# A change to a kernel

A Trainium2 kernel in raw Bass. Each change is traced through the code before it is run; then its result is given, and at the end why.

## The inputs

From the reference program:

~~~python
D_MODEL = 1024
BATCH = 1
SEQ = 256
DEPTH = 4
N_MIXERS = 3
HEAD_DIM = 64
PLE_DIM = 256
D_FF = 4 * D_MODEL
NORM_EPS = 1e-6
NEG_INF = -1e30
Q_BLOCK = 128
REL_BUCKETS = 32
REL_MAX_DIST = 128
REL_HEADS = D_MODEL // HEAD_DIM
DA_HEADS = D_MODEL // (2 * HEAD_DIM)
DA_IN = 3 * D_MODEL
NSA_HEADS = D_MODEL // HEAD_DIM
NSA_KV_GROUPS = 4
NSA_GROUP_SIZE = NSA_HEADS // NSA_KV_GROUPS
NSA_CMP_LEN = 32
NSA_CMP_STRIDE = 16
NSA_CMP_HIDDEN = 256
NSA_SEL_LEN = 64
NSA_TOP_N = 16
NSA_WINDOW = 512
NSA_Q_CHUNK = 64
NSA_FORCE_SCORE = 1e4
NSA_KV_DIM = NSA_KV_GROUPS * HEAD_DIM
NSA_IN = NSA_HEADS * HEAD_DIM + 6 * NSA_KV_DIM + 3 * NSA_HEADS
FOX_HEADS = D_MODEL // HEAD_DIM
FOX_IN = 3 * D_MODEL + FOX_HEADS
N_DA = (DEPTH + 2) // 3
N_NSA = (DEPTH + 1) // 3
N_FOX = DEPTH // 3
DEPTH_2 = 2
D_FF_2 = 2816
SSD_EXPAND = 2
SSD_D_INNER = SSD_EXPAND * D_MODEL
SSD_HEAD_DIM = 64
SSD_HEADS = SSD_D_INNER // SSD_HEAD_DIM
SSD_GROUPS = 4
SSD_HPG = SSD_HEADS // SSD_GROUPS
def setup_inputs(seed=0):
    out = dict(first_inputs(seed))
    for name, value in second_inputs(seed + 1).items():
        if name != "x":
            out[name + "_2"] = value
    return out
def setup_inputs(seed=0):
    import zlib
    import numpy as np
    out = dict(_drawn_inputs(seed))
    spreads = {}
    factors = {'da_subln': 2.905,
     'ln_ffn1_2': 8.0,
     'ln_mix_2': 7.162,
     'conv_b_2': 30.361,
     'd_skip_2': 28.112,
     'ssd_norm_2': 39.371,
     'q_lora_norm_2': 8.0,
     'kv_lora_norm_2': 8.0,
     'q_norm_2': 8.0,
     'k_norm_2': 8.0,
     'ln_ffn2_2': 8.0}
    for name, (base, spread) in spreads.items():
        noise = np.random.default_rng([zlib.crc32(name.encode()), seed]).standard_normal(out[name].shape)
        drawn = base * np.exp(spread * noise) if base else spread * noise
        out[name] = __import__('jax').numpy.asarray(drawn.astype(out[name].dtype))
    for name, factor in factors.items():
        out[name] = (out[name] * factor).astype(out[name].dtype)
    return out
~~~

## The kernel

This version passes the check below. Parts that the changes do not touch are left out, as marked.

~~~python
import math
from contextlib import ExitStack, contextmanager
import numpy as np
import concourse.bass as bass
from concourse import mybir
from concourse.alu_op_type import AluOpType as ALU
F32 = mybir.dt.float32
F32R = mybir.dt.float32r
I32 = mybir.dt.int32
ACT = mybir.ActivationFunctionType
AX = mybir.AxisListType
P = 128
# ... lines 13 to 15 left out
DC = D // P
# ... lines 17 to 32 left out
        self.eng, self.n, self.per, self.i, self.last = eng, {}, {}, None, None
# ... lines 34 to 36 left out
        self.last = s
# ... lines 38 to 111 left out
def build(nc, d, out, stop=None):
    ctx = ExitStack()
    with ctx:
# ... lines 115 to 122 left out
        ah, al = ahl[:, :, 0, :], ahl[:, :, 1, :]
# ... lines 124 to 140 left out
        s_md = sem("s_md")
# ... lines 142 to 248 left out
        bank = lambda b: ps[:, b, :].rearrange("p (g t) -> p g t", g=2)
# ... lines 250 to 268 left out
        def sp_wide(E, w, cols, kc=DC):
# ... lines 270 to 283 left out
        def sp_glu(E, w13, w2, between=None):
# ... lines 285 to 295 left out
        def act_hi(E):
            n = E.m
            if n >= len(sizes):
                return
            E.m += 1
            if n >= NS:
                E.eng.wait_ge(*read[n - NS])
            slot = n % NS
            E.eng.wait_ge(s_raw[slot], landed[n])
            nc.scalar.activation(wh[:, slot, 0:sizes[n]], raw[:, slot, 0:sizes[n]], ACT.Copy).then_inc(s_hi, E.adds(s_hi))
        def dve_lo(E):
            n = E.m
            if n >= len(sizes):
                return
            E.m += 1
            slot = n % NS
            E.eng.wait_ge(s_hi, n + 1)
            nc.vector.tensor_tensor(wl[:, slot, 0:sizes[n]], raw[:, slot, 0:sizes[n]], wh[:, slot, 0:sizes[n]].bitcast(F32), ALU.subtract).then_inc(s_lo, E.adds(s_lo))
# ... lines 314 to 321 left out
        def mm3(o, wa, wb, xa, xb, start, stop):
            nc.tensor.matmul(o, wa, xa, start=start, stop=False)
            nc.tensor.matmul(o, wa, xb, start=False, stop=False)
            return nc.tensor.matmul(o, wb, xa, start=False, stop=stop)
        def pe_T(E, xa, xb, b0, s, cols=S, kc=DC, k0=0, first=True, final=True, width=S, between=None):
            n, a, b = pe_block(E, cols, kc)
            nm = cols // P
            for m in range(nm):
                o = ps[:, b0 + m // 2, (m % 2) * S:(m % 2) * S + width]
                c = slice(m * P, (m + 1) * P)
                for k in range(kc):
                    last = mm3(o, a[:, k, c], b[:, k, c], xa[:, k0 + k], xb[:, k0 + k], first and k == 0 and m % 2 == 0, final and k == kc - 1 and m % 2 == 1)
                if m == nm - 1:
                    ends(E, n, last, s)
                elif m % 2 and final:
                    last.then_inc(s, E.adds(s))
                if between is not None:
                    between(m)
        def mm2(o, wa, wb, k, start, stop):
            both = ahl[:, k].rearrange("p a t -> p (a t)")
            if stop:
                nc.tensor.matmul(o[:, 0:S], wb, ah[:, k], start=False, stop=False)
                return nc.tensor.matmul(o, wa, both, start=False, stop=True)
            nc.tensor.matmul(o, wa, both, start=start, stop=False)
            return nc.tensor.matmul(o[:, 0:S], wb, ah[:, k], start=False, stop=False)
        def pe_wide(E, b0, s, between=None):
# ... lines 348 to 356 left out
        def dve_halves(E, b0, dst):
            E.eng.wait_ge(s_md, E.next(s_md))
# ... lines 359 to 362 left out
        def pe_pair(E, b0, s, after=None, xa=ah, xb=al, first=True, final=True):
            n0, a0, l0 = pe_block(E, S, DC)
            n1, a1, l1 = pe_block(E, S, DC)
            for k in range(DC):
                E.eng.wait_ge(s_ol, E.next(s_ol))
                for j, n, a, b in ((0, n0, a0, l0), (1, n1, a1, l1)):
                    for m in range(2):
                        c = slice(m * P, (m + 1) * P)
                        last = mm3(bank(b0 + j)[:, m, :], a[:, k, c], b[:, k, c], xa[:, k], xb[:, k],
                                   first and k == 0 and m == 0, final and k == DC - 1 and m == 1)
                    if k == DC - 1:
                        ends(E, n, last, s)
                if after is not None:
                    after(k)
        def pe_rows(E, xa, xb, out, s, cols=512, kcs=(4, 4)):
            k0 = 0
            for i, kc in enumerate(kcs):
                n, a, b = pe_block(E, cols, kc)
                final = i == len(kcs) - 1
                for q in range(NT):
                    for k in range(kc):
                        t = slice(q * P, (q + 1) * P)
                        last = mm3(out(q), xa[:, k0 + k, t], xb[:, k0 + k, t], a[:, k, :], b[:, k, :], k0 + k == 0, final and k == kc - 1)
# ... lines 386 to 389 left out
        def act_copy(E, dsts, b0):
            for n, dst in enumerate(dsts):
                E.eng.wait_ge(s_mm, E.next(s_mm))
                nc.scalar.activation(dst, bank(b0 + n) if len(dst.shape) == 3 else ps[:, b0 + n, :], ACT.Copy).then_inc(s_ev, E.adds(s_ev))
                act_hi(E)
        def pe_sums(E, pair, pairs, b, at=0):
# ... lines 396 to 429 left out
        def act_square(E, pair, src, s=s_sq):
# ... lines 431 to 441 left out
        def act_normed(E, nch, b, oh, mid=0, hi=0):
            act_std(E, nch, b)
            for _ in range(mid):
# ... lines 445 to 448 left out
            for _ in range(hi):
                act_hi(E)
        def dve_normed(E, src, gcol, nch, b, oh, ol, mid=0, lo=0):
            dve_rstd(E)
            for _ in range(mid):
                dve_lo(E)
            E.eng.wait_ge(s_rb, E.next(s_rb))
            def low(c):
                E.eng.wait_ge(s_oh, E.next(s_oh))
                nc.vector.tensor_tensor(ol[:, c, :], tn[:, c, :], oh[:, c, :].bitcast(F32), ALU.subtract).then_inc(s_ol, E.adds(s_ol))
            for c in range(nch):
                nc.vector.scalar_tensor_tensor(out=tn[:, c, :], in0=src[:, c, :], scalar=gcol(c), in1=ps[:, b, 0:S],
                                               op0=ALU.mult, op1=ALU.mult).then_inc(s_un, E.adds(s_un))
                if c:
                    low(c - 1)
            low(nch - 1)
            for _ in range(lo):
                dve_lo(E)
        def act_scaled(E, gcol, squares=True, his=()):
            for c in range(DC):
                if c in his:
                    for _ in range(his[c]):
                        act_hi(E)
                E.eng.wait_ge(s_x, E.next(s_x))
                if gcol is None:
                    nc.scalar.activation(ah[:, c, :], xT[:, c, :], ACT.Copy).then_inc(s_oh, E.adds(s_oh))
                else:
                    nc.scalar.activation(ah[:, c, :], xT[:, c, :], ACT.Copy, scale=gcol(c)).then_inc(s_oh, E.adds(s_oh))
                if squares and c % 2:
                    act_square(E, c // 2, xT[:, c - 1:c + 1, :], s_qd if c < 6 else s_sq)
        def dve_scaled(E, gcol, c):
            E.eng.wait_ge(s_oh, E.next(s_oh))
            if gcol is None:
                nc.vector.tensor_tensor(al[:, c, :], xT[:, c, :], ah[:, c, :].bitcast(F32), ALU.subtract).then_inc(s_ol, E.adds(s_ol))
            else:
                nc.vector.scalar_tensor_tensor(out=al[:, c, :], in0=xT[:, c, :], scalar=gcol(c), in1=ah[:, c, :].bitcast(F32),
                                               op0=ALU.mult, op1=ALU.subtract).then_inc(s_ol, E.adds(s_ol))
        def act_post(E, gcol, squares, ahead, added):
            for b in range(4):
                E.eng.wait_ge(s_mm, E.next(s_mm))
                act_square(E, b, bank(4 + b), s_qd if b < added else s_sq)
                nc.scalar.activation(yT[:, 2 * b:2 * b + 2, :], bank(4 + b), ACT.Copy).then_inc(s_yv, E.adds(s_yv))
# ... lines 491 to 511 left out
        def pe_outs(E, xa, xb):
            pe_pair(E, 4, s_mm, xa=xa, xb=xb)
            pe_T(E, xa, xb, 6, s_mm)
            pe_T(E, xa, xb, 7, s_mm)
# ... lines 516 to 521 left out
        def pe_down(E, u, n, s, after=None):
# ... lines 523 to 535 left out
        def pe_mlp(E):
            back, hs0 = E.n.get(s_hr, 0), E.n.get(s_hs, 0)
            def h(u, between=None):
# ... lines 539 to 542 left out
                pe_wide(E, 2 - 2 * (u % 2), s_md, between)
            def spread():
                pe_spread(E, 7, s_rs)
            pe_pair(E, 0, s_md)
# ... lines 547 to 575 left out
        def dve_mlp(E):
            dve_rstd(E)
            E.eng.wait_ge(s_st, E.next(s_st))
            for u in range(N_MLP):
                if u < 2:
                    E.eng.wait_ge(s_md, E.next(s_md))
                else:
                    dve_halves(E, 2 - 2 * (u % 2), rr[:, u % 2])
                nc.vector.scalar_tensor_tensor(out=rr[:, u % 2], in0=bank(u) if u < 2 else rr[:, u % 2], scalar=0.0, in1=st[:, :].unsqueeze(1).to_broadcast([P, 2, S]),
# ... lines 585 to 594 left out
                nc.vector.tensor_tensor(hl[:, u % 4], rr[:, u % 2], hh[:, u % 4].bitcast(F32), ALU.subtract).then_inc(s_hl, E.adds(s_hl))
# ... lines 596 to 601 left out
        def pe_p_rows(E):
            E.eng.wait_ge(s_p, E.next(s_p, 16))
            for c in range(2):
                for q in range(NT):
                    last = nc.tensor.transpose(bank(0)[:, c, q * P:(q + 1) * P], prow[:, q, c * P:(c + 1) * P], ident[:, :])
            last.then_inc(s_pt0, E.adds(s_pt0))
        def act_p_rows(E):
            E.eng.wait_ge(s_pt0, E.next(s_pt0))
            nc.scalar.activation(pT[:, :, :], bank(0), ACT.Copy).then_inc(s_pth, E.adds(s_pth))
        def dve_p_rows(E):
            E.eng.wait_ge(s_pth, E.next(s_pth))
            nc.vector.tensor_tensor(pTl[:, :, :], bank(0), pT[:, :, :].bitcast(F32), ALU.subtract).then_inc(s_ptl, E.adds(s_ptl))
        def pe_ple(E, normed):
            E.eng.wait_ge(s_ptl, E.next(s_ptl))
            n, a, b = pe_block(E, D, 2)
            for m in range(DC):
# ... lines 618 to 622 left out
                if m == DC - 1:
                    ends(E, n, last, s_md)
                elif m % 2:
                    last.then_inc(s_md, E.adds(s_md))
                if m == 0:
                    pe_spread(E, 3, s_rb)
            pe_pair(E, 0, s_mm)
            E.skip(s_sg, 4)
            pe_T(E, ah, al, 2, s_mm)
            if normed:
                pe_sums(E, 0, 4, 0)
            pe_T(E, ah, al, 3, s_mm)
# ... lines 635 to 638 left out
        def act_ple(E, normed):
            act_hi(E)
            def gate(j):
                E.eng.wait_ge(s_mm, E.next(s_mm))
                nc.scalar.activation(sg[:, 2 * j:2 * j + 2, :], bank(j), ACT.Tanh, scale=0.5).then_inc(s_sg, E.adds(s_sg))
# ... lines 644 to 647 left out
            gate(0)
            gate(1)
# ... lines 650 to 653 left out
            gate(2)
            act_hi(E)
            square(2)
            gate(3)
            square(3)
        def dve_ple(E, gcol=None):
            dve_lo(E)
            def add(j):
                w = sg[:, 2 * j:2 * j + 2, :]
                E.eng.wait_ge(s_md, E.next(s_md))
                E.eng.wait_ge(s_sg, E.next(s_sg))
                nc.vector.scalar_tensor_tensor(out=w, in0=w, scalar=1.0, in1=bank(4 + j), op0=ALU.add, op1=ALU.mult).then_inc(s_d, E.adds(s_d))
# ... lines 666 to 684 left out
        def pe_glu(E, s_up):
            base, tgs, hs0 = E.n.get(s_hr, 0), E.n.get(s_tg, 0), E.n.get(s_hs, 0)
            def h(u, between=None):
                if u >= 2:
                    E.eng.wait_ge(s_hs, hs0 + 2 * u - 3)
                pe_wide(E, 2, s_md, between)
# ... lines 691 to 695 left out
                pe_wide(E, 0, s_md)
            def spread():
                pe_spread(E, 7, s_rs)
            pe_pair(E, 0, s_md)
# ... lines 700 to 724 left out
        def dve_glu(E):
# ... lines 726 to 728 left out
            for u in range(N_GLU):
# ... lines 730 to 733 left out
                else:
                    E.eng.wait_ge(s_md, E.next(s_md))
                nc.vector.tensor_tensor(g, g if u else bank(0), rstd, ALU.mult).then_inc(s_tg, E.adds(s_tg))
                if u == 0:
                    E.eng.wait_ge(s_md, E.next(s_md))
                    nc.vector.tensor_tensor(v, bank(1), rstd, ALU.mult).then_inc(s_hr, E.adds(s_hr))
# ... lines 740 to 752 left out
                nc.vector.tensor_tensor(hl[:, u % 4], g, hh[:, u % 4].bitcast(F32), ALU.subtract).then_inc(s_hl, E.adds(s_hl))
                if u:
                    dve_lo(E)
        def dve_added(E, scale, gcol=None, los=(0, 0, 0, 1), s=s_x):
            for b in range(4):
                x = xT[:, 2 * b:2 * b + 2, :]
                E.eng.wait_ge(s_md, E.next(s_md))
                nc.vector.scalar_tensor_tensor(out=x, in0=bank(4 + b), scalar=scale, in1=x, op0=ALU.mult, op1=ALU.add).then_inc(s, E.adds(s, 2))
# ... lines 761 to 766 left out
                for _ in range(los[b]):
# ... lines 768 to 776 left out
        def pe_attention(E, n, score, value, wide, last=None):
# ... lines 778 to 819 left out
        def pe_strip(E, kind, b, m, blk):
# ... lines 821 to 823 left out
            for k in range(DC):
                if kind == "v":
                    last = mm3(o, ah[:, k, c], al[:, k, c], wa[:, k, :], wb[:, k, :], m == 0 and k == 0, m == 1 and k == DC - 1)
                else:
                    last = mm3(o, wa[:, k, c], wb[:, k, c], ah[:, k], al[:, k], m == 0 and k == 0, m == 1 and k == DC - 1)
            if m:
                ends(E, n, last, s_mm)
        def act_strip(E, kind, i, b):
            E.eng.wait_ge(s_mm, E.next(s_mm))
            dst = vv[:, :, S * i:S * i + S] if kind == "v" else qk[:, 2 * i:2 * i + 2, "qk".index(kind), :]
            nc.scalar.activation(dst, bank(b), ACT.Copy).then_inc(s_ev, E.adds(s_ev))
# ... lines 835 to 842 left out
        def pe_attention_strips(E, score, value, wide, ev, scd, last=None):
# ... lines 844 to 890 left out
        def act_attention(E, n, squares=False, strips=False):
# ... lines 892 to 926 left out
        def dve_attention(E, n, kind, scale, table, wide=64, strips=False):
# ... lines 928 to 975 left out
            for j in range(n):
# ... lines 977 to 983 left out
                if strips:
                    for _ in AHEAD[j - 1] if j else FIRST[3:]:
# ... lines 986 to 1001 left out
        def pe_turn(E, src, ready, step=0):
# ... lines 1003 to 1020 left out
        def act_turn(E, scale=1.0, oh=None):
            oh = ah if oh is None else oh
            for b in range(4):
                E.eng.wait_ge(s_tp, E.next(s_tp))
                for c in (2 * b, 2 * b + 1):
                    sc = scale(c) if callable(scale) else scale
                    last = nc.scalar.activation(oh[:, c, :], bank(b)[:, c % 2, :], ACT.Copy, scale=sc)
                last.then_inc(s_uh, E.adds(s_uh))
        def dve_turn(E, scale=1.0, oh=None, ol=None):
            oh, ol = (ah, al) if oh is None else (oh, ol)
            for b in range(4):
                E.eng.wait_ge(s_uh, E.next(s_uh))
                for c in (2 * b, 2 * b + 1):
                    sc = scale(c) if callable(scale) else scale
                    last = nc.vector.scalar_tensor_tensor(out=ol[:, c, :], in0=bank(b)[:, c % 2, :], scalar=sc, in1=oh[:, c, :].bitcast(F32),
                                                          op0=ALU.mult, op1=ALU.subtract)
# ... lines 1037 to 1096 left out
        def act_flip(E, half):
            for b in range(4):
                at = 8 * half + 2 * b
                E.eng.wait_ge(s_tp, E.next(s_tp))
                last = nc.scalar.activation(bias[:, at:at + 2, :], bank(2 + b), ACT.Copy)
# ... lines 1102 to 1121 left out
        def act_start(E):
            for b in range(4):
                E.eng.wait_ge(s_tp, E.next(s_tp))
                act_square(E, b, bank(b))
                nc.scalar.activation(xT[:, 2 * b:2 * b + 2, :], bank(b), ACT.Copy).then_inc(s_ev, E.adds(s_ev))
# ... lines 1127 to 1145 left out
        def dve_lam_end(E):
            E.eng.wait_ge(s_mixa, E.next(s_mixa, 2))
            for n, layer in enumerate(DA_L):
                nc.vector.tensor_scalar(lamn[:, n:n + 1], lsum[:, n, 1:2], lsum[:, n, 0:1], -LAM_INIT[layer], ALU.subtract, ALU.add).then_inc(s_d, E.adds(s_d))
# ... lines 1150 to 1152 left out
        def sp_qkv(E, w, between=None, narrow=None):
# ... lines 1154 to 1167 left out
        def pe_da(E, layer):
            ev, scd = E.n.get(s_ev, 0), E.n.get(s_scd, 0)
            score = pe_scores_heads(lambda j: qk[:, j, 1, :])
            pe_pair(E, 0, s_mm)
# ... lines 1172 to 1226 left out
        def pe_narrow(E, cols, kc, xa, xb, b, s):
# ... lines 1228 to 1230 left out
            for k in range(kc):
                c = slice(k * cols, k * cols + P)
                last = mm3(ps[:, b, 0:S], wh[:, n % NS, c], wl[:, n % NS, c], xa[:, k], xb[:, k], k == 0, k == kc - 1)
            ends(E, n, last, s)
        def pe_fox(E):
            ev, scd = E.n.get(s_ev, 0) + 1, E.n.get(s_scd, 0)
            score = pe_scores_heads(lambda j: qk[:, j, 1, :], True)
            pe_pair(E, 0, s_mm)
            pe_narrow(E, 16, 8, ah, al, 2, s_mm)
# ... lines 1240 to 1266 left out
        def dve_fox(E):
# ... lines 1268 to 1274 left out
            for _ in range(3):
# ... lines 1276 to 1280 left out
            nc.vector.tensor_tensor(fm[h, :], fm[h, :], fn[h, :], ALU.subtract).then_inc(s_d, E.adds(s_d))
# ... lines 1282 to 1289 left out
            for at in (32, 96):
                last = nc.vector.tensor_tensor(fcl[at:at + H64, :], fc[h, :], fcl[h, :].bitcast(F32), ALU.subtract)
# ... lines 1292 to 1326 left out
        def pe_nsa(E):
            ev = E.n.get(s_ev, 0)
            pe_pair(E, 0, s_mm)
            pe_rows(E, ah, al, lambda q: ps[:, 2, 64 * q:64 * q + 48], s_mm, cols=48, kcs=(8,))
            for j in range(4):
                pe_T(E, ah, al, 4 + j, s_mm)
# ... lines 1333 to 1340 left out
            pe_T(E, ah, al, 3, s_mm)
# ... lines 1342 to 1352 left out
            pe_T(E, ah, al, 4, s_mm)
# ... lines 1354 to 1369 left out
            pe_rows(E, ah, al, lambda q: ps[:, 3 + q, :], s_mm)
# ... lines 1371 to 1454 left out
        def dve_nsa(E):
            for _ in range(3):
# ... lines 1457 to 1460 left out
            for v in range(2):
# ... lines 1462 to 1468 left out
                nc.vector.tensor_tensor(gal[v], gat, gah[v].bitcast(F32), ALU.subtract).then_inc(s_op, E.adds(s_op))
                E.eng.wait_ge(s_op, E.sofar(s_op))
            for _ in range(8):
# ... lines 1472 to 1503 left out
            nc.vector.tensor_tensor(p15, p15, cmx[:, :].unsqueeze(2).to_broadcast([P, 32, NCMP]), ALU.subtract).then_inc(s_mix, E.adds(s_mix))
# ... lines 1505 to 1559 left out
        bh, bl = view(ar_r, 0, [P, DC, S]), view(ar_r, 2048, [P, DC, S])
# ... lines 1561 to 1621 left out
        def act_turnq(E, layer, u):
# ... lines 1623 to 1625 left out
            for i, b in enumerate(TB[u % 2]):
                E.eng.wait_ge(s_tp, E.next(s_tp))
                for c in range(2):
                    last = nc.scalar.activation(bhq[u % 2][:, 2 * i + c, :], bank(b)[:, c, :], ACT.Copy, scale=norm(4 * u + 2 * i + c))
                last.then_inc(s_uh, E.adds(s_uh))
        def dve_turnq(E, layer, u):
            norm = gg("ssd_norm_2", layer, 16)
            for i, b in enumerate(TB[u % 2]):
                E.eng.wait_ge(s_uh, E.next(s_uh))
                for c in range(2):
                    last = nc.vector.scalar_tensor_tensor(out=blq[u % 2][:, 2 * i + c, :], in0=bank(b)[:, c, :], scalar=norm(4 * u + 2 * i + c),
                                                          in1=bhq[u % 2][:, 2 * i + c, :].bitcast(F32), op0=ALU.mult, op1=ALU.subtract)
                last.then_inc(s_ol, E.adds(s_ol, 2))
        def pe_ssd(E, layer):
# ... lines 1640 to 1658 left out
            def z_half(i):
                n, a, b = pe_block(E, 512, 4)
                for q in range(NT):
                    for k in range(4):
                        t = slice(q * P, (q + 1) * P)
                        last = mm3(ps[:, q, :], ah[:, 4 * i + k, t], al[:, 4 * i + k, t], a[:, k, :], b[:, k, :], i == 0 and k == 0, i == 1 and k == 3)
# ... lines 1665 to 1688 left out
            pe_pair(E, 0, s_mm)
            pe_narrow(E, 32, 8, ah, al, 7, s_mm)
            for i in range(2, 12):
                if i >= 4:
                    E.eng.wait_ge(s_cin, cin0 + i - 3)
                pe_T(E, ah, al, i % 4, s_mm)
# ... lines 1695 to 1701 left out
            for g in range(4):
# ... lines 1703 to 1724 left out
                if g < 3:
                    pe_T(E, ah, al, 4, s_mm)
                else:
                    pe_narrow(E, 64, 8, ah, al, 4, s_mm)
# ... lines 1729 to 1748 left out
            for u in range(4):
                for b in range(2):
# ... lines 1751 to 1753 left out
                    for k in range(4):
                        if b == 0:
                            E.eng.wait_ge(s_ol, E.next(s_ol))
                        for m in range(4):
# ... lines 1758 to 1760 left out
                            if u == 3 and k == 3 and m == 1:
                                last.then_inc(s_md, E.adds(s_md))
                    ends(E, n, last, s_md if u == 3 else s_wd)
# ... lines 1764 to 1785 left out
        def act_ssd(E, layer):
# ... lines 1787 to 1797 left out
            for i in range(13):
                if i < 12:
                    src = bank(i % 4)
# ... lines 1801 to 1852 left out
            for g in range(4):
# ... lines 1854 to 1873 left out
                src, dst = (bank(4), (ckT, cqT[:, 0:2], cqT[:, 2:4])[g]) if g < 3 else (ps[0:64, 4, 0:S], krT[0:64, :])
# ... lines 1875 to 1898 left out
            nc.scalar.activation(rk[:, :, :], bank(3), ACT.Copy)
# ... lines 1900 to 1907 left out
        def dve_latent(E, src, gcol, r, nch, at, oh, ol):
            def low(c):
                E.eng.wait_ge(s_oh, E.next(s_oh))
                nc.vector.tensor_tensor(ol[:, c, :], tn[:, at + c, :], oh[:, c, :].bitcast(F32), ALU.subtract).then_inc(s_ol, E.adds(s_ol))
            for c in range(nch):
                nc.vector.scalar_tensor_tensor(out=tn[:, at + c, :], in0=src[:, c, :], scalar=gcol(c), in1=r, op0=ALU.mult, op1=ALU.mult).then_inc(s_un, E.adds(s_un))
                if c:
                    low(c - 1)
            low(nch - 1)
# ... lines 1917 to 2077 left out
        def pe_mla(E, layer):
# ... lines 2079 to 2096 left out
            for b in range(4):
                E.eng.wait_ge(s_ev, ev + 4 + b + 1)
                pe_T(E, ah, al, b, s_mm)
# ... lines 2100 to 2104 left out
            E.eng.wait_ge(s_sg, sg + 2)
            ev += 8
            for b in range(2):
                for j in (2 * b, 2 * b + 1):
                    for q in range(NT):
                        last = nc.tensor.transpose(ps[:, b, (j % 2) * S + q * P:(j % 2) * S + (q + 1) * P],
                                                   rb[:, q, 2 * j:2 * j + 2, :].rearrange("p h n -> p (h n)"), ident[:, :])
                last.then_inc(s_tp, E.adds(s_tp))
            for b in range(4):
                E.eng.wait_ge(s_gd, eight + b + 1)
                for h in (2 * b, 2 * b + 1):
                    for q in range(NT):
                        last = nc.tensor.transpose(ps[:, 4 + b, (h % 2) * S + q * P:(h % 2) * S + (q + 1) * P], rows[:, q, h, :], ident[:, :])
                last.then_inc(s_tp, E.adds(s_tp))
            E.eng.wait_ge(s_sg, sg + 4)
            pe_rows(E, cqh, cql, lambda q: ps[:, 2 + q, :], s_mm, kcs=(4,))
            E.eng.wait_ge(s_ev, ev + 2)
            pe_T(E, cqh, cql, 0, s_mm, cols=512, kc=4)
            E.eng.wait_ge(s_ev, ev + 4)
            pe_T(E, cqh, cql, 4, s_mm, cols=512, kc=4)
            E.eng.wait_ge(s_ev, ev + 6)
            E.eng.wait_ge(s_qc, qc + 3)
            for b, at in ((0, 3), (1, 6)):
                for j in (2 * b, 2 * b + 1):
                    for q in range(NT):
                        last = nc.tensor.transpose(ps[:, at, (j % 2) * S + q * P:(j % 2) * S + (q + 1) * P],
                                                   rb[:, q, 2 * j:2 * j + 2, :].rearrange("p h n -> p (h n)"), ident[:, :])
                last.then_inc(s_tp, E.adds(s_tp))
            E.eng.wait_ge(s_sq, E.next(s_sq, 4))
            for q in range(NT):
                for h in range(8):
                    last = nc.tensor.matmul(ps[:, 2, 8 * q + h:8 * q + h + 1], sqn[:, h, q * P:(q + 1) * P], ones[:, 0:1], start=q == 0 and h == 0, stop=q == 1 and h == 7)
            last.then_inc(s_qc, 1)
            E.skip(s_ev, 12)
            scd, e, pc, od, sg = (E.n.get(s, 0) for s in (s_scd, s_e, s_pc, s_od, s_sg))
            def scores(j):
                if j >= 2:
                    E.eng.wait_ge(s_scd, scd + j - 1)
                for c in range(2):
                    for q, (a, b) in enumerate(COLS):
                        mm = score_mla(j, c, slice(q * P, (q + 1) * P), slice(0, b - a), ps[:, 2 * (j % 2) + c, a:b])
                mm.then_inc(s_sc, E.adds(s_sc))
            def turn(j):
                E.eng.wait_ge(s_e, e + j + 1)
                for c in range(2):
                    for t in range(3):
                        mm = nc.tensor.transpose(ps[:, 4 + c, t * P:(t + 1) * P], scb[:, j % 2, c, t * P:(t + 1) * P], ident[:, :])
                mm.then_inc(s_pt, E.adds(s_pt))
            def values(j):
                E.eng.wait_ge(s_pc, pc + j + 1)
                if j:
                    E.eng.wait_ge(s_od, od + j)
                for c in range(2):
                    o = ps[:, 6, c * S:(c + 1) * S]
                    nc.tensor.matmul(o[:, 0:P], ptb[0][:, c, 0:P], vm[:, 0, j, c, :], start=True, stop=True)
                    nc.tensor.matmul(o[:, P:S], ptb[0][:, c, P:2 * P], vm[:, 0, j, c, :], start=True, stop=False)
                    mm = nc.tensor.matmul(o[:, P:S], ptb[0][:, c, 2 * P:], vm[:, 1, j, c, :], start=False, stop=True)
                mm.then_inc(s_o, E.adds(s_o))
            def gate(j):
                if j:
                    E.eng.wait_ge(s_sg, sg + j)
                pe_T(E, ah, al, 7, s_mm)
            gate(0)
            E.eng.wait_ge(s_ev, E.sofar(s_ev))
            scores(0)
            E.eng.wait_ge(s_qc, qc + 5)
            scores(1)
            gate(1)
            turn(0)
            scores(2)
            values(0)
            turn(1)
            scores(3)
            values(1)
            gate(2)
# ... lines 2180 to 2198 stand in the diff
            pe_T(E, bh, bl, 7, s_md)
        def act_mla(E, layer, gcol):
            kc, qc, eight = 5 * layer, 6 * layer, 8 * layer
            for b in range(2):
                for q in range(NT):
                    for n in range(2):
                        E.eng.wait_ge(s_mm, E.next(s_mm))
                        src = ps[:, 2 * q + n, :].rearrange("p (h a n) -> p h a n", h=2, a=2)
                        j = 2 * b + n
                        nc.scalar.activation(ksq[:, q, 2 * j:2 * j + 2, :], src[:, :, 0, :], ACT.Square)
                        last = nc.scalar.activation(rows[:, q, 2 * j:2 * j + 2, :], src[:, :, 0, :], ACT.Copy)
                        if q and n:
                            last.then_inc(s_kc, 1)
                        nc.scalar.activation(vm[:, q, j], src[:, :, 1, :], ACT.Copy).then_inc(s_ev, E.adds(s_ev))
                act_hi(E)
            E.eng.wait_ge(s_kc, kc + 3)
            nc.scalar.activation(kn[:, :, :], kn[:, :, :], ACT.Sqrt, scale=1.0 / 192, bias=epsc).then_inc(s_kc, 1)
            for b in range(4):
                if b >= 2:
                    E.eng.wait_ge(s_gd, eight + b - 1)
                E.eng.wait_ge(s_mm, E.next(s_mm))
                nc.scalar.activation(ge1[:, b % 2], bank(b), ACT.Tanh, scale=0.5).then_inc(s_sg, E.adds(s_sg))
                act_hi(E)
            for b in range(2):
                E.eng.wait_ge(s_tp, E.next(s_tp))
                nc.scalar.activation(qkr[:, 2 * b:2 * b + 2, 1, :], bank(b), ACT.Copy).then_inc(s_ev, E.adds(s_ev))
            for b in range(4):
                E.eng.wait_ge(s_tp, E.next(s_tp))
                nc.scalar.activation(qkn[:, 2 * b:2 * b + 2, 1, :], bank(4 + b), ACT.Copy, scale=gqk).then_inc(s_ev, E.adds(s_ev))
            E.eng.wait_ge(s_gd, eight + 4)
            for q in range(NT):
                E.eng.wait_ge(s_mm, E.next(s_mm))
                nc.scalar.activation(qrsq[:, q], ps[:, 2 + q, :].rearrange("p (h n) -> p h n", n=64), ACT.Square).then_inc(s_qc, 1)
            act_hi(E)
            for b, at in enumerate((0, 1, 4, 5)):
                E.eng.wait_ge(s_mm, E.next(s_mm))
                nc.scalar.activation(sqn[:, 2 * b:2 * b + 2, :], bank(at), ACT.Square).then_inc(s_sq, E.adds(s_sq))
                nc.scalar.activation(qkn[:, 2 * b:2 * b + 2, 0, :], bank(at), ACT.Copy).then_inc(s_ev, E.adds(s_ev))
                if b % 2:
                    act_hi(E)
            for b, at in ((0, 3), (1, 6)):
                E.eng.wait_ge(s_tp, E.next(s_tp))
                nc.scalar.activation(qkr[:, 2 * b:2 * b + 2, 0, :], bank(at), ACT.Copy).then_inc(s_ev, E.adds(s_ev))
            E.eng.wait_ge(s_qc, qc + 5)
            nc.scalar.activation(rq[:, :], rq[:, :], ACT.Sqrt, bias=e192).then_inc(s_qc, 1)
            def gate(b):
                E.eng.wait_ge(s_mm, E.next(s_mm))
                nc.scalar.activation(ge2[b][:, :, :], bank(7), ACT.Tanh, scale=0.5).then_inc(s_sg, E.adds(s_sg))
                act_hi(E)
            def exps(j):
                E.eng.wait_ge(s_mx, E.next(s_mx))
                for c in range(2):
                    for q, (a, b) in enumerate(COLS):
                        x = scb[:, j % 2, c, a:b]
                        act = nc.scalar.activation(x, x, ACT.Exp, bias=nm[:, j % 2, c, q:q + 1], accum_out=sums[:, j % 3, c, q:q + 1])
                act.then_inc(s_e, E.adds(s_e))
            def probs():
                E.eng.wait_ge(s_pt, E.next(s_pt))
                nc.scalar.activation(ptb[0][:, :, :], ps[:, 4:6, 0:384], ACT.Copy).then_inc(s_pc, E.adds(s_pc))
# ... lines 2258 to 2264 stand in the diff
            exps(1)
            gate(1)
            probs()
            exps(2)
            probs()
            exps(3)
# ... lines 2271 to 2283 stand in the diff
            act_hi(E)
        TWO_PI = 2 * math.pi
        def dve_angles(E):
            nc.vector.tensor_copy(posf, posi[:, :]).then_inc(s_d, E.adds(s_d))
            E.eng.wait_ge(E.last, E.sofar(E.last))
            for q in range(NT):
                last = nc.vector.tensor_scalar(ang[:, q, :], cinv[:, :], posf[:, q:q + 1], None, ALU.mult)
            last.then_inc(s_d, E.adds(s_d))
            E.eng.wait_ge(E.last, E.sofar(E.last))
            magic = 12582912.0
            nc.vector.tensor_scalar(kr2, ang, 1.0 / TWO_PI, magic, ALU.mult, ALU.add).then_inc(s_d, E.adds(s_d))
            E.eng.wait_ge(E.last, E.sofar(E.last))
            nc.vector.tensor_scalar(kr2, kr2, magic, None, ALU.subtract).then_inc(s_d, E.adds(s_d))
            E.eng.wait_ge(E.last, E.sofar(E.last))
            for part in (6.28125, TWO_PI - 6.28125):
                nc.vector.scalar_tensor_tensor(out=ang, in0=kr2, scalar=-part, in1=ang, op0=ALU.mult, op1=ALU.add).then_inc(s_d, E.adds(s_d))
                E.eng.wait_ge(E.last, E.sofar(E.last))
            pi = 3.1415925
            nc.vector.tensor_scalar(trig[:, 0], ang, -pi, pi, ALU.max, ALU.min).then_inc(s_d, E.adds(s_d))
            nc.vector.tensor_scalar(ang, ang, math.pi / 2, None, ALU.add).then_inc(s_d, E.adds(s_d))
            E.eng.wait_ge(E.last, E.sofar(E.last))
            nc.vector.tensor_scalar(kr2, ang, math.pi, -TWO_PI, ALU.is_gt, ALU.mult).then_inc(s_d, E.adds(s_d))
            E.eng.wait_ge(E.last, E.sofar(E.last))
            nc.vector.tensor_tensor(ang, ang, kr2, ALU.add).then_inc(s_d, E.adds(s_d))
            E.eng.wait_ge(E.last, E.sofar(E.last))
            nc.vector.tensor_scalar(trig[:, 1], ang, -pi, pi, ALU.max, ALU.min).then_inc(s_tri, 1)
        def dve_key_rope(E):
            k3 = krg[:, :].unsqueeze(1).to_broadcast([P, NT, 64])
            nc.vector.tensor_tensor(kg, krr[:, :, :], k3, ALU.mult).then_inc(s_d, E.adds(s_d))
            nc.vector.tensor_tensor(ksq1[:, :, :], krr[:, :, :], krr[:, :, :], ALU.mult).then_inc(s_d, E.adds(s_d))
            E.eng.wait_ge(E.last, E.sofar(E.last))
            nc.vector.tensor_reduce(krs[:, :], ksq1[:, :, :], AX.X, ALU.add)
            nc.vector.tensor_tensor(kt[:, 0], kg[:, :, 0:32], trig[:, 1], ALU.mult)
            nc.vector.tensor_tensor(kt[:, 1], kg[:, :, 32:64], trig[:, 0], ALU.mult)
            nc.vector.tensor_tensor(kt[:, 2], kg[:, :, 32:64], trig[:, 1], ALU.mult)
            nc.vector.tensor_tensor(kt[:, 3], kg[:, :, 0:32], trig[:, 0], ALU.mult).then_inc(s_d, E.adds(s_d))
            E.eng.wait_ge(E.last, E.sofar(E.last))
            nc.vector.tensor_tensor(kro[:, :, 0:32], kt[:, 0], kt[:, 1], ALU.subtract)
            nc.vector.tensor_tensor(kro[:, :, 32:64], kt[:, 2], kt[:, 3], ALU.add).then_inc(s_d, E.adds(s_d))
            E.eng.wait_ge(E.last, E.sofar(E.last))
        def dve_query_rope(E, qc):
            for q in range(NT):
                E.eng.wait_ge(s_qc, qc + q + 1)
                nc.vector.tensor_tensor(qg[:, q], ps[:, 2 + q, :].rearrange("p (h n) -> p h n", n=64), qrg[:, :].unsqueeze(1).to_broadcast([P, 8, 64]), ALU.mult).then_inc(s_d, E.adds(s_d))
            E.eng.wait_ge(E.last, E.sofar(E.last))
            t1, t2 = qg[:, :, :, 0:32], qg[:, :, :, 32:64]
            bt = lambda a: trig[:, a].unsqueeze(2).to_broadcast([P, NT, 8, 32])
            for x, y, op, at in ((t1, t2, ALU.subtract, 0), (t2, t1, ALU.add, 32)):
                nc.vector.tensor_tensor(rt1, x, bt(1), ALU.mult)
                nc.vector.tensor_tensor(rt2, y, bt(0), ALU.mult).then_inc(s_d, E.adds(s_d))
                E.eng.wait_ge(s_d, E.sofar(s_d))
                last = nc.vector.tensor_tensor(rb[:, :, :, at:at + 32], rt1, rt2, op)
                if at:
                    last.then_inc(s_qc, 1)
                else:
                    last.then_inc(s_d, E.adds(s_d))
                    E.eng.wait_ge(s_d, E.sofar(s_d))
            nc.vector.tensor_reduce(qrs.rearrange("p (q h) -> p q h", q=NT), qrsq[:, :, :, :], AX.X, ALU.add).then_inc(s_d, E.adds(s_d))
        def dve_gate1(E, b):
            g = ge1[:, b % 2]
            E.eng.wait_ge(s_sg, E.next(s_sg))
            nc.vector.scalar_tensor_tensor(out=g, in0=g, scalar=1.0, in1=st[:, :].unsqueeze(1).to_broadcast([P, 2, S]), op0=ALU.add, op1=ALU.mult).then_inc(s_d, E.adds(s_d))
            E.eng.wait_ge(s_d, E.sofar(s_d))
            E.eng.wait_ge(s_md, E.next(s_md))
            nc.vector.tensor_tensor(mg[:, 2 * b:2 * b + 2, :], g, bank(4 + b), ALU.mult).then_inc(s_gd, E.adds(s_gd))
        def dve_mla(E, layer, gcol):
            kc, qc = 5 * layer, 6 * layer
            dve_lo(E)
            E.eng.wait_ge(s_kc, kc + 1)
            nc.vector.tensor_reduce(kn[:, :, 0:4], ksq[:, :, 0:4, :], AX.X, ALU.add)
            dve_lo(E)
            E.eng.wait_ge(s_kc, kc + 2)
            nc.vector.tensor_reduce(kn[:, :, 4:8], ksq[:, :, 4:8, :], AX.X, ALU.add).then_inc(s_d, E.adds(s_d))
            E.eng.wait_ge(s_d, E.sofar(s_d))
            nc.vector.tensor_tensor(kn[:, :, :], kn[:, :, :], krs[:, :].unsqueeze(2).to_broadcast([P, NT, 8]), ALU.add).then_inc(s_kc, 1)
            dve_gate1(E, 0)
            E.eng.wait_ge(s_kc, kc + 4)
            nc.vector.reciprocal(kn[:, :, :], kn[:, :, :]).then_inc(s_d, E.adds(s_d))
            E.eng.wait_ge(s_d, E.sofar(s_d))
            nc.vector.tensor_tensor(rb, kro[:, :, :].unsqueeze(2).to_broadcast([P, NT, 8, 64]), kn[:, :, :].unsqueeze(3).to_broadcast([P, NT, 8, 64]), ALU.mult)
            for q in range(NT):
                last = nc.vector.tensor_tensor(rows[:, q], rows[:, q], kn[:, q, :].unsqueeze(2).to_broadcast([P, 8, P]), ALU.mult)
            last.then_inc(s_kc, 1)
            dve_lo(E)
            for b in range(1, 4):
                dve_gate1(E, b)
                dve_lo(E)
            dve_query_rope(E, qc)
            for _ in range(3):
                dve_lo(E)
            E.eng.wait_ge(s_qc, qc + 4)
            E.eng.wait_ge(s_d, E.sofar(s_d))
            nc.vector.tensor_tensor(rq[:, :], ps[:, 2, 0:16], qrs[:, :], ALU.add).then_inc(s_qc, 1)
            E.eng.wait_ge(s_qc, qc + 6)
            nc.vector.reciprocal(rq[:, :], rq[:, :]).then_inc(s_d, E.adds(s_d))
            E.eng.wait_ge(s_d, E.sofar(s_d))
            def scaled(j):
                E.eng.wait_ge(s_sc, E.next(s_sc))
                for c in range(2):
                    for q, (a, b) in enumerate(COLS):
                        k = 8 * q + 2 * j + c
                        op = nc.vector.scalar_tensor_tensor(out=scb[:, j % 2, c, a:b], in0=ps[:, 2 * (j % 2) + c, a:b], scalar=rq[:, k:k + 1], in1=mask[:, S - (b - a):],
                                                            op0=ALU.mult, op1=ALU.add)
                op.then_inc(s_scd, E.adds(s_scd))
                E.eng.wait_ge(s_scd, E.sofar(s_scd))
                for q, (a, b) in enumerate(COLS):
                    op = nc.vector.tensor_reduce(nm[:, j % 2, :, q], scb[:, j % 2, :, a:b], AX.X, ALU.max, negate=True)
                op.then_inc(s_mx, E.adds(s_mx))
            def out(j):
                r = rs[:, j % 2]
                E.eng.wait_ge(s_e, E.next(s_e))
                nc.vector.reciprocal(r, sums[:, j % 3]).then_inc(s_d, E.adds(s_d))
                E.eng.wait_ge(s_d, E.sofar(s_d))
                E.eng.wait_ge(s_o, E.next(s_o))
                src = ps[:, 6, :].rearrange("p (c q n) -> p c q n", c=2, q=NT)
                dst = orow.rearrange("p q (j c n) -> p c q j n", c=2, n=P)[:, :, :, j, :]
                nc.vector.tensor_tensor(dst, src, r.unsqueeze(3).to_broadcast([P, 2, NT, P]), ALU.mult).then_inc(s_od, E.adds(s_od))
# ... lines 2401 to 2407 stand in the diff
            scaled(1)
            dve_lo(E)
            scaled(2)
            out(0)
            scaled(3)
            out(1)
# ... lines 2414 to 2425 stand in the diff
                nc.vector.tensor_tensor(bl[:, c, :], mg[:, c, :], bh[:, c, :].bitcast(F32), ALU.subtract).then_inc(s_ol, E.adds(s_ol))
            for b in range(4):
                g, m = ge2[b][:, :, :], mg[:, 2 * b:2 * b + 2, :]
                E.eng.wait_ge(s_md, E.next(s_md))
                E.eng.wait_ge(s_sg, E.next(s_sg))
# ... lines 2431 to 2438 stand in the diff
                pe_sums(E, b, 4, 0)
            pe_spread(E, 3, s_rb)
        def act_mix(E):
            for b in range(4):
                E.eng.wait_ge(s_x, E.next(s_x, 2))
                act_square(E, b, xT[:, 2 * b:2 * b + 2, :])
            act_normed(E, DC, 0, ah, hi=1)
        def pe_second(E, layer):
            pe_glu(E, s_md)
            pe_mix(E)
            pe_ssd(E, layer)
            pe_mla(E, layer)
            pe_glu(E, s_md)
        def act_second(E, layer):
            act_glu(E)
            act_mix(E)
            act_ssd(E, layer)
            act_mla(E, layer, gg("ln_ffn2_2", layer, 8))
            act_glu(E)
            if layer + 1 < DEPTH2:
                act_scaled(E, gg("ln_ffn1_2", layer + 1, 8))
                act_hi(E)
        def dve_second(E, layer):
            dve_glu(E)
            dve_added(E, 0.5, None, (0, 0, 0, 0))
            dve_normed(E, xT, gg("ln_mix_2", layer, 8), DC, 3, ah, al, lo=1)
            dve_ssd(E, layer)
            dve_mla(E, layer, gg("ln_ffn2_2", layer, 8))
            dve_glu(E)
            if layer + 1 < DEPTH2:
                dve_added(E, 0.5, gg("ln_ffn1_2", layer + 1, 8))
            else:
                dve_added(E, 0.5, None, (0, 0, 0, 0), s_fin)
        fin = view(ar, 0, [P, NT, D])
        def pe_end(E):
            E.eng.wait_ge(s_fin, 8)
            for q in range(NT):
                for b in range(2):
                    for c in range(4):
                        last = nc.tensor.transpose(ps[:, 2 * q + b, c * P:(c + 1) * P], xT[:, 4 * b + c, q * P:(q + 1) * P], ident[:, :])
                    last.then_inc(s_tp, E.adds(s_tp))
        def act_end(E):
            for q in range(NT):
                for b in range(2):
                    E.eng.wait_ge(s_tp, E.next(s_tp))
                    nc.scalar.activation(fin[:, q, 512 * b:512 * b + 512], ps[:, 2 * q + b, :], ACT.Copy).then_inc(s_mixa, E.adds(s_mixa))
                E.eng.wait_ge(s_mixa, E.sofar(s_mixa))
                E.eng.dma_start(out[0].rearrange("(q p) n -> q p n", p=P)[q], fin[:, q, :]).then_inc(s_out, 16)
            E.eng.wait_ge(s_out, 16 * NT)
        block = ctx.enter_context(nc.Block())
        @block.sync
        def _(eng):
            E = Track(eng)
            sp_first(E)
            for layer in range(DEPTH):
                if layer % 3 == 0:
                    sp_qkv(E, d["da_w_in"][layer // 3], sp_consts if layer == 0 else None)
                    sp_strips(E, d["da_w_out"][layer // 3])
                elif layer == 1:
                    sp_nsa(E)
                else:
                    sp_fox(E)
                sp_rest(E, layer)
            for layer in range(DEPTH2):
                sp_second(E, layer)
        @block.gpsimd
        def _(eng):
            E = Track(eng)
            pool_start(E)
            for _ in range(DEPTH):
                pool_added(E, 3)
                pool_added(E, 3)
                pool_added(E, 2)
            for _ in range(2 * DEPTH2):
                pool_added(E, 3)
        @block.tensor
        def _(eng):
            E = Track(eng)
            pe_start(E)
            for layer in range(DEPTH):
# ... lines 2519 to 2524 left out
                pe_outs(E, ah, al)
# ... lines 2526 to 2533 left out
        def _(eng):
            E = Track(eng)
            act_start(E)
            act_normed(E, DC, 6, ah, mid=2, hi=2)
            act_lam(E)
            for layer in range(DEPTH):
                if layer:
                    act_normed(E, DC, 0, ah, hi=1)
# ... lines 2542 to 2561 left out
        def _(eng):
            E = Track(eng)
            dve_start(E)
            dve_normed(E, xT, g1(0, 0), DC, 7, ah, al, mid=2, lo=2)
            dve_lam(E)
            for layer in range(DEPTH):
                if layer:
                    dve_normed(E, xT, g1(layer, 0), DC, 3, ah, al, lo=1)
                if layer % 3 == 0:
                    lamL[0] = layer // 3
                    for _ in range(3):
# ... lines 2573 to 2611 left out
~~~

## The check

Each version is built for the chip and then run in the instruction-level simulator with its race detector on. The run must end, and the outputs must be finite and agree with the reference within bounds. A version can fail by a data race, a semaphore race, a deadlock, NaN or inf, wrong values, a read of memory that it has not written, or a refusal by the build. The simulator fills memory that was never written with NaN and refuses most reads of bytes that still belong to an earlier tile.

## Change 1, to the kernel above

~~~diff
--- before.py
+++ after.py
@@ -2180,19 +2180,19 @@
             turn(2)
             values(2)
             turn(3)
+            gate(3)
             values(3)
             E.eng.wait_ge(s_od, od + 3)
             for b in range(3):
                 pe_turn_bank(E, b, orow)
-            gate(3)
             for s in (s_scd, s_e, s_pc, s_od, s_sg):
                 E.skip(s, 4)
             E.eng.wait_ge(s_od, E.sofar(s_od))
             pe_turn_bank(E, 3, orow)
-            pe_pair(E, 4, s_md, xa=bh, xb=bl)
-            pe_T(E, bh, bl, 6, s_md)
+            pe_pair(E, 4, s_md)
+            pe_T(E, ah, al, 6, s_md)
             E.eng.wait_ge(s_sg, E.sofar(s_sg))
-            pe_T(E, bh, bl, 7, s_md)
+            pe_T(E, ah, al, 7, s_md)
             E.skip(s_gd, 4)
             pe_pair(E, 4, s_md, xa=bh, xb=bl)
             pe_T(E, bh, bl, 6, s_md)
@@ -2258,7 +2258,7 @@
             def turned(b):
                 E.eng.wait_ge(s_tp, E.next(s_tp))
                 for c in (2 * b, 2 * b + 1):
-                    last = nc.scalar.activation(bh[:, c, :], bank(b)[:, c % 2, :], ACT.Copy)
+                    last = nc.scalar.activation(ah[:, c, :], bank(b)[:, c % 2, :], ACT.Copy)
                 last.then_inc(s_uh, E.adds(s_uh))
             gate(0)
             exps(0)
@@ -2271,13 +2271,14 @@
             gate(2)
             probs()
             probs()
-            for b in range(3):
+            gate(3)
+            for b in range(4):
                 turned(b)
-            gate(3)
-            turned(3)
-            for _ in range(4):
+            for _ in range(2):
                 act_hi(E)
             for c in range(DC):
+                if c in (2, 4):
+                    act_hi(E)
                 E.eng.wait_ge(s_mg, E.next(s_mg))
                 nc.scalar.activation(bh[:, c, :], mg[:, c, :], ACT.Copy).then_inc(s_oh, E.adds(s_oh))
             act_scaled(E, gcol, True, {0: 2, 4: 1})
@@ -2401,7 +2402,7 @@
             def turned(b):
                 E.eng.wait_ge(s_uh, E.next(s_uh))
                 for c in (2 * b, 2 * b + 1):
-                    last = nc.vector.tensor_tensor(bl[:, c, :], bank(b)[:, c % 2, :], bh[:, c, :].bitcast(F32), ALU.subtract)
+                    last = nc.vector.tensor_tensor(al[:, c, :], bank(b)[:, c % 2, :], ah[:, c, :].bitcast(F32), ALU.subtract)
                 last.then_inc(s_ol, E.adds(s_ol, 2))
             E.skip(s_pt, 4)
             scaled(0)
@@ -2414,12 +2415,11 @@
             dve_lo(E)
             out(2)
             dve_lo(E)
+            dve_lo(E)
             out(3)
-            for b in range(3):
+            for b in range(4):
                 turned(b)
-            dve_lo(E)
-            turned(3)
-            for _ in range(4):
+            for _ in range(2):
                 dve_lo(E)
             def low(c):
                 E.eng.wait_ge(s_oh, E.next(s_oh))
@@ -2431,8 +2431,13 @@
                 nc.vector.scalar_tensor_tensor(out=g, in0=g, scalar=1.0, in1=bank(4 + b), op0=ALU.add, op1=ALU.mult).then_inc(s_gd, E.adds(s_gd))
                 E.eng.wait_ge(s_gd, E.sofar(s_gd))
                 nc.vector.tensor_tensor(m, m, g, ALU.add).then_inc(s_mg, E.adds(s_mg, 2))
-            for c in range(DC):
-                low(c)
+                if b:
+                    low(2 * b - 2)
+                    low(2 * b - 1)
+                if b in (1, 2):
+                    dve_lo(E)
+            low(DC - 2)
+            low(DC - 1)
             dve_added(E, 0.5, gcol, (0, 2, 1, 1))
         def pe_mix(E):
             for b in range(4):
~~~

### Trace

1. Hunks in order.
 - PE: `gate(3)` moves from after three `pe_turn_bank` calls to just before `values(3)`. It touches bank 7, one weight block and s_mm.
 - PE: the first output projection reads `ah`/`al` instead of `bh`/`bl` (banks 4 to 7, s_md).
 - ACT: `turned` writes `ah[:, c, :]`.
 - ACT: `gate(3)` precedes all four `turned`. The four later `act_hi` become two, plus one at c=2 and one at c=4 of the mg copy loop.
 - DVE: `turned` writes `al`. One `dve_lo` moves before `out(3)`. Four later ones become two, plus one at b=1 and one at b=2.
 - DVE: `low(c)` is interleaved, with 2b-2 and 2b-1 run at b=1,2,3 and 6,7 afterwards.

2. Are the old contents of `ah`/`al` still needed when `turned` overwrites them? Their last reader is `gate(3)`, `pe_T(E, ah, al, 7, s_mm)`. It now precedes the transposes on PE, where matmuls complete in program order. ACT waits s_mm in `gate(3)`, then s_tp in `turned(0)`. DVE writes `al` after `E.eng.wait_ge(s_uh, ...)`. Both writes follow the read. In the old order `gate(3)` came after three transposes, so the move is what permits the new destination.

3. PE `gate(3)` waits `sg + 3`, raised by ACT `gate(2)`. ACT runs exps(3), gate(2), probs, probs, gate(3). PE runs turn(2), values(2), turn(3), gate(3), values(3).
 - turn(3) needs e+4 from exps(3).
 - gate(2) needs an s_mm that PE issued long before.
 - values(3) needs pc+4 from the last probs, which needs turn(3), and od+3 from `out(2)`.
 No wait points forward. Bank 7 was read by gate(2) before sg+3, so rewriting it is ordered.

4. Weight counts.
 - ACT before: gate(3) one plus four, making 5. After: 1+2+2=5.
 - DVE before: the lo before out(2), one after it, one after turned(2), then four, making 7. After: 1+2+2+2=7.
 PE block order is unchanged: G3, W0 to W3 for the first projection, V0 to V3 for the second. The value of NS and `read` lie in left-out lines. The spacing of `act_scaled(..., {0: 2, 4: 1})` and the `act_hi` after it fits a lead of four blocks, so gate(0) to gate(3) convert W0, W1, W2, W3.

5. Can the moved `dve_lo` before `out(3)` hang? Under that lead it is lo(W3), waiting on hi(W3) in ACT gate(3). That waits for PE to have read G3. PE reads G3 before values(3), so it does not need out(3). G3's lo comes before `scaled(0)`, already past. With out(2) earlier on DVE, od+3 is also given. With a shorter lead the block waited on is older still, and the same order holds.

6. The two lo after the turned calls are V0 and V1. Their hi wait for reads of W0 and W1, at the end of the first `pe_pair`. That pair waits s_ol eight times. `turned(0..3)` on DVE gives 2 each, making 8, all before those two lo. PE then has W2 ready for bank 6. It waits s_sg (gate(3) done) and runs W3 into bank 7.

7. Middle loop by hand.
 - b=0: DVE waits s_md, adds 2 to s_mg. ACT copies c=0,1 and raises s_oh twice.
 - b=1: DVE waits the second s_md, adds to mg, then low(0), low(1) use those two s_oh. `dve_lo` is V2. ACT at c=2 runs act_hi before its s_mg wait, and it needs W2 read, which PE reaches without DVE's help.
 - b=2: third s_md, then low(2), low(3) after ACT c=2,3, whose s_mg came at b=1. lo is V3, whose hi at c=4 needs W3 read. W3's halves exist from step 5.
 - b=3: low(4), low(5), then low(6), low(7).
 No cycle appears. Total s_ol is again eight for the second `pe_pair`.

8. Does the second pair overwrite unread PSUM? Formerly all lows followed every bank read. Now low(0) releases k=0, which writes banks 4 and 5. On DVE low(0) follows the b=1 reads: b=0 and b=1 each execute `E.eng.wait_ge(s_gd, E.sofar(s_gd))` after reading `bank(4 + b)`. Banks 4 and 5 are therefore consumed. Bank 6 is written only after k=7, needing low(7), after b=3. Bank 7 comes later still. DVE reading banks 6 and 7 while PE fills 4 and 5 uses different banks, which the Trainium skill's PSUM page permits.

9. Is `bh` overwritten while PE still reads it? Before, four act_hi ahead of the copies waited for the W reads. Those no longer all stand first, since two moved to c=2 and c=4. But W0 to W3 now read `ah`/`al`, so the first projection has no claim on `bh`. Second readers V wait s_ol per k, and low(c) follows the copy of c through s_oh. Later k are written while earlier k are read, in disjoint slices.

10. `low(c)` reads mg written by the same engine. DVE order alone does not make that safe, as the VectorE page says. low waits s_oh, ACT's copy had waited s_mg, and the add increments s_mg, so the chain covers it. The next b touches other mg chunks.

11. `act_scaled` later rewrites `ah`, and it waits s_x. That comes from `dve_added` after the V s_md, behind W on PE. DVE's `al` write follows s_oh. Both W readers are finished.

12. First-projection banks: 4 and 5 were last read by probs (pc+4 waited in values(3)). Bank 6 is covered by `E.eng.wait_ge(s_od, E.sofar(s_od))`, and 7 by s_sg. The `ah`/`al` operands use the same tile forms as `pe_T(E, ah, al, ...)` and `act_turn`, so they are legal.

13. ge2[3] is written earlier now, possibly while values(3) runs. Formerly three turned calls, hence out(2), came first. Its placement is in left-out lines; if it shared bytes with `vm`, `ptb`, `sums` or `orow`, a race would follow. ge2[0] to ge2[2] are already written during attention, but that does not settle ge2[3]. `bh` and `bl`, views of `ar_r`, are now written later than before, behind s_mg, when the attention rows have been transposed.

14. Weighing: the printed lines order every moved access and the counts balance. The riskiest new access is the second pair writing banks 4 and 5 early, closed by the b=1 s_gd wait before `low(0)`. The remaining doubt is where ge2[3] lies, which could only yield a race. The forecast is a pass.

Verdict before the run: it passes the check (chance of passing: 80 in 100).

### Result

The version passed the check. It also gave the right result on a Trainium2 chip.

## Why change 1 passed

A near version deadlocked:

~~~text
DeadlockException: Deadlock detected!
simulate(): machine quiescent with 45 timeline(s) still parked — deadlock:
  core 0 I-1016: parked on SemWait { wait: SyncWait { sync_type: semaphore, id: 107, ant_name: Some("s_lo"), wait_mode: sem_ge_imm, wait_value: Some(302), wait_reg: None }, receive_overhead_ns: 0 }
  core 0 I-1549: parked on SemWait { wait: SyncWait { sync_type: semaphore, id: 185, ant_name: Some("s_qd"), wait_mode: sem_ge_imm, wait_value: Some(37), wait_reg: None }, receive_overhead_ns: 35 }
[cut]
~~~

From that version to this one:

~~~diff
--- before.py
+++ after.py
@@ -2420,5 +2420,5 @@
             for b in range(4):
                 turned(b)
-            for _ in range(4):
+            for _ in range(2):
                 dve_lo(E)
             def low(c):
@@ -2435,4 +2435,6 @@
                     low(2 * b - 2)
                     low(2 * b - 1)
+                if b in (1, 2):
+                    dve_lo(E)
             low(DC - 2)
             low(DC - 1)
~~~

The easiest place to break is the hand-off of two weight blocks between the queues. ACT now runs one `act_hi` at c=2 and one at c=4 of its mg copy loop, behind `E.eng.wait_ge(s_mg, E.next(s_mg))` for c=0 and 1, then for c=2 and 3. Each `dve_lo` waits `E.eng.wait_ge(s_hi, n + 1)`. The third lo after the four `turned` calls therefore needs b=0's `s_mg`, and the fourth needs b=1's. `for _ in range(2):` and `if b in (1, 2): dve_lo(E)` place them after those increments.

The near version kept all four lo before the b loop. After two, DVE waits for the hi at c=2. ACT cannot reach it without `s_mg` from b=0, which stands behind DVE's own wait. That is a cycle of two waits. The wait on `s_lo` for 302 is likely the sync queue, which needs that third block split before it loads a later one. The wait on `s_qd` for 37 is likely downstream, for squares that ACT has not reached. The message names neither engine, and the printed part does not show the two-wait cycle. The rule comes from the code: each queue here passes its own waits in program order, so a wait must not stand before an increment that its producer needs.

The trace in hindsight. The forecast was right. Step 7 decided it: it puts the hi at c=2 after b=0's `s_mg` and the lo at b=1 after that, then repeats this for c=4 and b=2. Step 4's counts, 5 and 5 for ACT and 7 and 7 for DVE, recount correctly, but they alone would not separate this version from the near one, whose DVE total is also 7.

The block names in steps 4 to 7 rest on a guessed lead of four, and what PE waits for before a block in steps 5 to 7 on the unprinted `pe_block`; step 8 needs only the printed `s_ol` waits in `pe_pair` and the printed `s_gd` waits. Step 13's doubt about where `ge2[3]` lies rests on left-out lines. The simulator's race detector met no race there, and the chip run gave the right result, which alone does not prove order.

To carry over. When paired conversions of a weight ring are moved into a loop on one queue, match the n-th `act_hi` with the n-th `dve_lo` and check that the consumer's wait stands after every increment that the producer needs first; equal totals do not show this.
